# A change to a kernel

A Trainium2 kernel in Tile for eight cores. Each change is traced through the code before it is run; then its result is given, and at the end why.

## The inputs

From the reference program:

~~~python
D_MODEL = 1024
BATCH = 1
SEQ = 256
DEPTH = 2
GRID_W = 64
CTX_LEN = 256
EPS = 1e-6
N_MOD = 9
MIX_W = D_MODEL
POOL_W = MIX_W // 4
GLA_W = MIX_W // 4
ATT_W = MIX_W // 4
FNET_W = MIX_W - POOL_W - GLA_W - ATT_W
POOL_WINDOWS = (2, 4, 8, 16)
POOL_GW = POOL_W // len(POOL_WINDOWS)
GLA_HEADS = 4
GLA_DV = GLA_W // GLA_HEADS
GLA_DK = GLA_DV // 2
GLA_RANK = 16
GLA_TAU = 16.0
GLA_CHUNK = 64
ATT_HD = 64
ATT_QH = ATT_W // ATT_HD
ATT_KVH = 2
ATT_GROUP = ATT_QH // ATT_KVH
ROPE_FREQS = ATT_HD // 4
ROPE_THETA = 10000.0
Q_BLOCK = 128
FNET_HEADS = 4
FNET_HD = FNET_W // FNET_HEADS
D_FF = 2816
PROJ_SIZES = (POOL_W,
              GLA_HEADS * GLA_DK, GLA_HEADS * GLA_DK, GLA_W, GLA_RANK, GLA_RANK, GLA_W,
              ATT_QH * ATT_HD, ATT_KVH * ATT_HD, ATT_KVH * ATT_HD,
              FNET_W)
D_IN = sum(PROJ_SIZES)
kernel_name = 'hybrid_parallel_group_diffusion_block'
_drawn_inputs = setup_float32
def setup_float32(seed: int = 0) -> dict:
    key = jax.random.key(0)
    ks = jax.random.split(key, 24)
    f32 = jnp.float32
    L, D = DEPTH, D_MODEL
    def nrm(k, shape, s):
        return jax.random.normal(k, shape, f32) * s
    return {
        'x': nrm(ks[0], (BATCH, SEQ, D), 1.0),
        'c': nrm(ks[1], (BATCH, D), 1.0),
        'ctx': nrm(ks[2], (BATCH, CTX_LEN, D), 1.0),
        'c_ctx': nrm(ks[3], (D,), 1.0),
        'w_mod': nrm(ks[4], (L, D, N_MOD * D), 0.5 * D ** -0.5),
        'b_mod': nrm(ks[5], (L, N_MOD * D), 0.01),
        'norm_g': 1.0 + nrm(ks[6], (L, 3, D), 0.02),
        'ffn_wg': nrm(ks[7], (L, 2, D, D_FF), D ** -0.5),
        'ffn_wu': nrm(ks[8], (L, 2, D, D_FF), D ** -0.5),
        'ffn_wd': nrm(ks[9], (L, 2, D_FF, D), D_FF ** -0.5),
        'w_in': nrm(ks[10], (L, D, D_IN), D ** -0.5),
        'w_out': nrm(ks[11], (L, MIX_W, D), MIX_W ** -0.5),
        'pool_w': nrm(ks[12], (L, len(POOL_WINDOWS), POOL_GW, POOL_GW), POOL_GW ** -0.5),
        'pool_scale': 1.0 + nrm(ks[13], (L, POOL_W), 0.1),
        'gla_wa': nrm(ks[14], (L, 2, GLA_RANK, GLA_HEADS * GLA_DK), GLA_RANK ** -0.5),
        'gla_ba': nrm(ks[15], (L, 2, GLA_HEADS * GLA_DK), 0.1),
        'gla_norm': 1.0 + nrm(ks[16], (L, GLA_DV), 0.02),
        'att_qnorm': 1.0 + nrm(ks[17], (L, ATT_HD), 0.02),
        'att_knorm': 1.0 + nrm(ks[18], (L, ATT_HD), 0.02),
        'fnet_w': nrm(ks[19], (L, FNET_W, FNET_W), FNET_W ** -0.5),
        'final_norm': 1.0 + nrm(ks[20], (D,), 0.02),
    }
def setup_float32(seed=0):
    import zlib
    import numpy as np
    out = dict(_drawn_inputs(seed))
    spreads = {}
    factors = {'b_mod': 4.073,
     'norm_g': 5.725,
     'pool_scale': 2.929,
     'gla_ba': 8.0,
     'gla_norm': 8.0,
     'att_qnorm': 8.0,
     'att_knorm': 8.0,
     'final_norm': 2.955}
    for name, (base, spread) in spreads.items():
        noise = np.random.default_rng([zlib.crc32(name.encode()), seed]).standard_normal(out[name].shape)
        drawn = base * np.exp(spread * noise) if base else spread * noise
        out[name] = __import__('jax').numpy.asarray(drawn.astype(out[name].dtype))
    for name, factor in factors.items():
        out[name] = (out[name] * factor).astype(out[name].dtype)
    return out
def setup_inputs():
    return {k: jnp.asarray(v).astype(jnp.bfloat16) for k, v in setup_float32(0).items()}
~~~

## The kernel

This version passes the check below. Parts that the changes do not touch are left out, as marked.

~~~python
import heapq
import ml_dtypes
import numpy as np
from concourse import bass, mybir
from concourse.kernels.custom_comms.mesh import tile_mesh_einops_device
BF = mybir.dt.bfloat16
HF = mybir.dt.float16
HS = 64.0
F32 = mybir.dt.float32
I32 = mybir.dt.int32
ACT = mybir.ActivationFunctionType
ALU = mybir.AluOpType
AX = mybir.AxisListType
GROUPS = [list(range(8))]
EPS = 1e-6
EPS_HI = float(np.float32(EPS).astype(ml_dtypes.bfloat16))
EPS_LO = EPS - EPS_HI
ALLC = ("core_a", "core_b", "hbm")
FT = [(0, 128), (128, 128), (256, 96)]
STREAMS = ("C", "L")
def input_shard_spec():
    return {
# ... lines 23 to 103 left out
def kernel(tc, ins, outs, dbg=None):
# ... lines 105 to 107 left out
    with tc.sbuf_pool(name="cst", bufs=1) as cp, \
# ... lines 109 to 111 left out
        def const(shape, dt, name):
            return cp.tile(shape, dt, name=name)
        def bank(dt=F32, cols=512, parts=128):
            return pp.tile([parts, cols], dt, name="bank", tag="bank", bufs=8)
        def wtile(shape, name, bufs=2, dt=BF):
            return wp.tile(shape, dt, name=name, tag=name, bufs=bufs)
        def act(shape, dt, name, bufs=1):
            return ap.tile(shape, dt, name=name, tag=name, bufs=bufs)
        def dump(name, ap_):
            if dbg is not None:
                dbg(nc, name, ap_)
# ... lines 123 to 137 left out
        def wm_tile(k):
            l, lo, n, _ = wmods[k]
            wmods[k][3] = cp.tile([128, 8, n * 128], BF, name=f"wmod{k}", tag=f"wmod{k % 2}", bufs=1)
            return wmods[k][3]
        def wm_src(k):
            l, lo, n, _ = wmods[k]
            return ins["w_mod"][l, :, bass.ds(pid * (n * 128) + lo, n * 128)].rearrange("(c p) n -> p c n", p=128)
# ... lines 145 to 152 left out
        def mm(*args, **kw):
            last_pe[0] = nc.tensor.matmul(*args, **kw)
            return last_pe[0]
        def keep_warm(b, n, cols=256):
            for _ in range(n):
                nc.tensor.matmul(b[:, 0:cols], identh[:], big_warm[:, 0:cols], start=True, stop=True)
        def ld(out, in_):
            i = nc.sync.dma_start(out=out, in_=in_)
            if held[0] is not None:
                tc.add_manual_dep(i.ins, held[0].ins.name,
                                  mybir.DependencyInfo(mybir.DependencyClass.Sync, mybir.DependencyReason.DATA), reason="pace")
        def load_wmod(k):
            t, src = wm_tile(k), wm_src(k)
            n = 2 if wmods[k][2] == 3 else 4
            for h in range(n):
                w = 8 // n
                ld(out=t[:, w * h:w * h + w, :], in_=src[:, w * h:w * h + w, :])
                yield
# ... lines 171 to 206 left out
        def load_small():
            for dd in range(2):
                nc.scalar.dma_start(out=wa[16 * dd:16 * dd + 16, :, 32 * dd:32 * dd + 32], in_=ins["gla_wa"][:, dd].rearrange("l r k -> r l k"))
            nc.scalar.dma_start(out=ba[:], in_=ins["gla_ba"][:].rearrange("l d k -> l (d k)").unsqueeze(0))
            nc.scalar.dma_start(out=smallb[0:32, :], in_=ins["gla_norm"][:].rearrange("l v -> v l"))
            nc.scalar.dma_start(out=smallb[64:96, :], in_=ins["pool_scale"][:].rearrange("l v -> v l"))
            nc.scalar.dma_start(out=bd[0:64, :, 0:32], in_=ins["pool_w"][:, 0].rearrange("l c d -> c l d"))
            for k, name in enumerate(("att_qnorm", "att_knorm")):
                nc.scalar.dma_start(out=gq[:, :, k, :], in_=ins[name][:].partition_broadcast(128))
# ... lines 216 to 222 left out
            def cols(dst, lo, n):
                ld(out=dst, in_=w_in[:, bass.ds(lo, n) if not isinstance(lo, int) else slice(lo, lo + n)]
                                  .rearrange("(c p) n -> p c n", p=128))
# ... lines 226 to 316 left out
        def first_transposes():
            px = bank(BF, 1024)
            for c in range(8):
                nc.tensor.transpose(px[:, 64 * c:64 * c + 64], xrows[:, 128 * c:128 * c + 128], identb[0:64, 0:64])
            for s, name in enumerate(STREAMS):
                x[name] = const([128, 8, 32], F32, "x" + name)
                nc.vector.tensor_copy(x[name][:], px[:, 0:512].rearrange("p (c t) -> p c t", c=8)[:, :, 32 * s:32 * s + 32])
            pst = bank(BF, 1024)
            nc.tensor.transpose(pst[:, 0:16], stage[0:16, :], identb[0:16, 0:16])
            nc.scalar.activation(sc[:, 1, :], pst[:, 0:8], ACT.Silu)
            nc.scalar.activation(sc[:, 0, :], pst[:, 8:16], ACT.Silu)
        def gain_transposes():
            pn = bank(BF, 1024)
            nc.tensor.transpose(pn[:, 0:72], stage[:, :], identb[0:72, 0:72])
            nc.tensor.transpose(pn[:, 72:144], bst[:, 0, :], identb[0:72, 0:72])
            nc.tensor.transpose(pn[:, 144:216], bst[:, 1, :], identb[0:72, 0:72])
            nc.vector.tensor_copy(gains[:], pn[:, 0:216])
        def bmod(l):
            return gains[:, 72 + 72 * l:144 + 72 * l]
        mod = [const([128, 72, 2], F32, f"mod{l}") for l in range(2)]
        mine_copy, last_dve = [None], [None]
        def compute_mod(k):
            l, lo, n, w = wmods[k]
            pm = bank()
            for b in range(n):
                for c in range(8):
                    mm(pm[:, 2 * b:2 * b + 2], w[:, c, 128 * b:128 * b + 128], sc[:, :, c],
                                     start=c == 0, stop=c == 7)
            mine = const([128, 2 * n], F32, f"modmine{k}")
            mine_copy[0] = nc.vector.tensor_copy(mine[:], pm[:, 0:2 * n])
            allm = const([128, 8, 2 * n], F32, f"modall{k}")
            tile_mesh_einops_device(tc, allm[:], mine[:], repeat="R p f -> S p R f", replica_groups=GROUPS, stream="M")
            wmods[k][3] = allm
        def finish_mod(k):
            l, lo, n, allm = wmods[k]
            b0 = lo // 128
            nc.vector.tensor_tensor(mod[l][:, b0:b0 + 8 * n, :], allm[:].rearrange("p r (b s) -> p (r b) s", s=2),
                                    bmod(l)[:, b0:b0 + 8 * n].unsqueeze(2).broadcast_to([128, 8 * n, 2]), op=ALU.add)
        A = [const([128, 3, 8, 2], F32, f"A{l}") for l in range(2)]
        G = [const([128, 3, 8, 2], F32, f"G{l}") for l in range(2)]
        def parts(l):
            return mod[l][:].rearrange("p (j k c) s -> p j k c s", j=3, k=3)
        def scales(l, js):
            gn = gains[:, 16 + 24 * l:40 + 24 * l].rearrange("p (j c) -> p j c", j=3)[:, js]
            for k in range(js.stop - js.start):
                j = js.start + k
                last_dve[0] = nc.vector.scalar_tensor_tensor(A[l][:, j], parts(l)[:, j, 1], 1.0,
                                               gn[:, k].unsqueeze(2).broadcast_to([128, 8, 2]), op0=ALU.add, op1=ALU.mult)
        def gates(l, js):
            for j in range(js.start, js.stop):
                nc.vector.tensor_scalar(G[l][:, j], parts(l)[:, j, 2], 1.0 if j == 1 else 0.5 * HS, None, op0=ALU.mult)
        def mods(l, j, s):
            si = STREAMS.index(s)
            return A[l][:, j, :, si], parts(l)[:, j, 0, :, si]
        def gate_of(l, j, s):
            return G[l][:, j, :, STREAMS.index(s)]
        def bc_t(v8):
            return v8.unsqueeze(2).broadcast_to([128, 8, 32])
        def bc_c(v32):
            return v32.unsqueeze(1).broadcast_to([128, 8, 32])
        def rsqrt(v, tag, T, by_act):
            n = v.shape[1]
            y = act([128, n], F32, "ny" + tag)
            if by_act:
                nc.scalar.activation(y[:], v, ACT.Ln)
                yield T + 0.3
                nc.scalar.activation(y[:], y[:], ACT.Exp, scale=-0.5)
                yield T + 0.6
            else:
                h = act([128, n], I32, "nh" + tag)
                nc.vector.tensor_scalar(h[:], v.bitcast(I32), 1, None, op0=ALU.logical_shift_right)
                yield T + 0.2
                nc.vector.tensor_scalar(y[:].bitcast(I32), h[:], -1.0, 1597463007.0, op0=ALU.mult, op1=ALU.add)
                u, q = act([128, n], F32, "nu" + tag), act([128, n], F32, "nq" + tag)
                yield T + 0.4
                nc.vector.tensor_tensor(u[:], y[:], v, op=ALU.mult)
                yield T + 0.65
                nc.vector.tensor_tensor(u[:], u[:], y[:], op=ALU.mult)
                yield T + 0.9
                nc.vector.tensor_scalar(q[:], u[:], 0.375, -1.25, op0=ALU.mult, op1=ALU.add)
                yield T + 1.15
                nc.vector.tensor_tensor(u[:], u[:], q[:], op=ALU.mult)
                yield T + 1.4
                nc.vector.scalar_tensor_tensor(y[:], u[:], 1.875, y[:], op0=ALU.add, op1=ALU.mult)
                yield T + 1.6
            return y
        def norm_stats(s, T, by_act):
            sq = act([128, 8, 32], BF, "sq" + s)
            nc.scalar.activation(sq[:], x[s][:], ACT.Square)
            yield T + 0.4
            ps = bank()
            mm(ps[:, 0:32], ones2[:], epsr[:, 0:32], start=True, stop=False)
            for c in range(8):
                mm(ps[:, 0:32], onesd[:], sq[:, c, :], start=False, stop=c == 7)
            yield T + 0.8
            return (yield from rsqrt(ps[:, 0:32], s, T + 0.8, by_act))
        full, got, hids = {}, {}, {}
        SCF = 3
        def pieces(s, l, j, kind):
            return 2
        def gather(s, h, p=0, n=1):
            if p == 0:
                full[s] = []
            f = act([128, 8 // n, 8, 32], HF, f"full{n}{p}" + s)
            full[s].append(f)
            tile_mesh_einops_device(tc, f[:], h, repeat="R p c t -> S p c R t", replica_groups=GROUPS, stream=s + "AB"[p])
        begun = []
        def norm_begin(cs):
            if not begun:
                begun.extend([act([128, 8, 32], BF, "sqL"), act([128, 8, 32], F32, "xaL"), bank()])
                mm(begun[2][:, 0:32], ones2[:], epsr[:, 0:32], start=True, stop=False)
            sq, xa, ps = begun
            nc.scalar.activation(sq[:, cs], x["L"][:, cs], ACT.Square)
            nc.vector.tensor_tensor(xa[:, cs], x["L"][:, cs], mods(1, 2, "L")[0][:, cs].unsqueeze(2).broadcast_to([128, 4, 32]), op=ALU.mult)
            for c in range(cs.start, cs.stop):
                mm(ps[:, 0:32], onesd[:], sq[:, c, :], start=False, stop=c == 7)
        def norm_gather(s, l, j, T, by_act):
            a, sh = mods(l, j, s)
            if (s, l, j) == ("L", 1, 2):
                xa = begun[1]
                r = yield from rsqrt(begun[2][:, 0:32], s, T + 0.8, by_act)
            else:
                xa = act([128, 8, 32], F32, "xa" + s)
                nc.vector.tensor_tensor(xa[:], x[s][:], bc_t(a), op=ALU.mult)
                r = yield from norm_stats(s, T, by_act)
            n = pieces(s, l, j, "ag")
            w = 8 // n
            for p in range(n):
                cs = slice(w * p, w * p + w)
                nc.vector.tensor_tensor(xa[:, cs], xa[:, cs], r[:].unsqueeze(1).broadcast_to([128, w, 32]), op=ALU.mult)
                if n == 1:
                    yield T + (1.8 if by_act else 2.85)
                h = act([128, w, 32], HF, f"h{n}{p}" + s)
                nc.vector.tensor_tensor(h[:], xa[:, cs], sh[:, cs].unsqueeze(2).broadcast_to([128, w, 32]), op=ALU.add)
                gather(s, h[:], p, n)
        def scatter(s, gate, mats, T, nfill=0, npc=1, alone=False):
            w = 8 // npc
            part = [act([128, w, 8, 32], HF, f"part{npc}{p}" + s) for p in range(npc)]
            got[s] = []
            n, early = len(mats), 3
            pds = {}
            def products(oc, ks):
                if oc not in pds:
                    pds[oc] = bank()
                for k in ks:
                    lhs, rhs = mats[k]
                    mm(pds[oc][:, 0:256], lhs(oc), rhs, start=k == 0, stop=k == n - 1)
            if nfill:
                pds[0] = bank()
                keep_warm(pds[0], nfill)
            for oc in range(early):
                products(oc, range(n - 1))
            if nfill:
                pds[early] = bank()
                keep_warm(pds[early], nfill)
            yield T + 0.131 * (n - 1) * early
            for oc in range(8):
                products(oc, range(n - 1, n) if oc < early else range(n))
                yield T + 0.131 * ((n - 1) * max(early, oc + 1) + oc + 1)
                src = pds[oc][:, 0:256].rearrange("p (s t) -> p s t", s=8)
                dst = part[oc // w][:, oc % w, :, :]
                if oc % (2 if alone else 3):
                    nc.scalar.activation(dst, src, ACT.Copy, scale=gate[:, oc:oc + 1])
                else:
                    nc.vector.tensor_scalar(dst, src, gate[:, oc:oc + 1], None, op0=ALU.mult)
                if oc % w == w - 1:
                    g = act([128, 8, w, 32], HF, f"got{npc}{oc // w}" + s)
                    got[s].append(g)
                    tile_mesh_einops_device(tc, g[:], part[oc // w][:],
                                            rearrange="R p c S t -> S p R c t", replica_groups=GROUPS, stream=s + "AB"[oc // w])
        def reduce_dve(s, T):
            n = len(got[s])
            w = 8 // n
            for p, g in enumerate(got[s]):
                t4, t2 = act([128, 4, w, 32], HF, f"t4{p}" + s), act([128, 2, w, 32], HF, f"t2{p}" + s)
                t1 = act([128, w, 32], F32, f"t1{p}" + s)
                nc.vector.tensor_tensor(t4[:], g[:, 0:4], g[:, 4:8], op=ALU.add)
                nc.vector.tensor_tensor(t2[:], t4[:, 0:2], t4[:, 2:4], op=ALU.add)
                nc.vector.tensor_tensor(t1[:], t2[:, 0], t2[:, 1], op=ALU.add)
                cs = slice(w * p, w * p + w)
                nc.vector.tensor_tensor(x[s][:, cs], x[s][:, cs], t1[:], op=ALU.add)
                yield T + 1.1 * (p + 1)
        def reduce_add(s, T, nfill=0, after=None, late=1.1):
            n = len(got[s])
            xs, c = x[s][:].rearrange("p c t -> p (c t)"), 256 // n
            for p, g in enumerate(got[s]):
                ps = bank()
                keep_warm(ps, nfill if p else 0)
                for r in range(8):
                    mm(ps[:, 0:c], identh[:], g[:, r, :, :].rearrange("p c t -> p (c t)"), start=r == 0, stop=r == 7)
                if p and after is not None:
                    after(slice(0, 4))
                if p == n - 1:
                    yield T + late
                cs = slice(c * p, c * p + c)
                nc.vector.tensor_tensor(xs[:, cs], xs[:, cs], ps[:, 0:c], op=ALU.add)
            if after is not None:
                after(slice(4, 8))
            yield T + 1.5
        fin = []
        def final_begin(cs):
            xa, xs = act([128, 4, 32], F32, f"xf{cs.start}"), x["L"][:, cs]
            sq = act([128, 4, 32], BF, f"sqf{cs.start}")
            nc.scalar.activation(sq[:], xs, ACT.Square)
            nc.vector.tensor_tensor(xa[:], xs, final_g[:, cs].unsqueeze(2).broadcast_to([128, 4, 32]), op=ALU.mult)
            if not fin:
                fin.extend([[bank(parts=32) for _ in range(4)], bank(parts=32)])
                mm(fin[1][:, 0:1], epsr[:, 0:32], ones2[:, 0:1], start=True, stop=False)
            for c in range(4):
                mm(fin[1][:, 0:1], sq[:, c, :], onesd[:, 0:1], start=False, stop=cs.start + c == 7)
            for c in range(4):
                nc.tensor.transpose(fin[0][(cs.start + c) // 2][:, 128 * (c % 2):128 * (c % 2) + 128], xa[:, c, :], ident32)
        def ffn(s, l, j, T):
            wg, wu, wd = ffnw[l, j]
            hid, h = act([128, 3, 256], HF, "hid" + s), full[s]
            for f, (lo, m) in enumerate(FT):
                pg = bank()
                if f == 0 and (l, j) == (1, 1):
                    keep_warm(pg, 12)
                pu = pg[0:m, 256:512]
                if f == 0 and (l, j) == (1, 1):
                    pu = bank()[0:m, 0:256]
                    for cs in (range(4), range(4, 8)):
                        for o, w in ((pg[0:m, 0:256], wg), (pu, wu)):
                            for c in cs:
                                mm(o, w[:, c, lo:lo + m], flat(h, c), start=c == 0, stop=c == 7)
                for g, w in ((0, wg), (1, wu)) if (f, l, j) != (0, 1, 1) else ():
                    for c in range(8):
                        mm(pg[0:m, 256 * g:256 * g + 256], w[:, c, lo:lo + m], flat(h, c), start=c == 0, stop=c == 7)
                    yield T + 2.3 * f + 1.15 * g + (0.75 if f == 2 and g == 1 else 1.15)
                sg = act([128, 256], F32, "sg" + s)
                nc.scalar.activation(sg[0:m, :], pg[0:m, 0:256], ACT.Silu)
                nc.vector.scalar_tensor_tensor(hid[0:m, f, :], sg[0:m, :], 1.0 / HS, pu, op0=ALU.mult, op1=ALU.mult)
            yield T + 7.1
            gate = gate_of(l, 0 if j == 0 else 2, s)
            yield from scatter(s, gate, [(lambda oc, f=f, m=m: wd[0:m, f, 128 * oc:128 * oc + 128], hid[0:m, f, :])
                                         for f, (lo, m) in enumerate(FT)], T + 7.1, 0, pieces(s, l, j, "ffn"), (l, j) == (1, 1))
            R = T + (11.9 if (s, j) == ("L", 0) else 13.4)
            yield R
            if (s, l, j) in [('C', 1, 0), ('L', 1, 0), ('C', 0, 1), ('L', 0, 1)]:
                yield from reduce_dve(s, R + 0.0)
            else:
                yield from reduce_add(s, R, 3 if (l, j) == (1, 1) else 0, final_begin if (l, j) == (1, 1) else None)
            dump(f"x{l}{'ac'[j]}{s}", x[s])
        def flat(h, c):
            k = 8 // len(h)
            return h[c // k][:, c % k, :, :].rearrange("p r t -> p (r t)")
        FILL0 = {"C": 0, "L": 1}
        kt_keep, vv_keep = {}, {}
        big = {}
        for k, shp, dt in (("cn", [128, 2, 256], BF), ("sn", [128, 2, 256], BF), ("pool", [128, 2, 256], BF), ("mask", [128, 768], BF),
                           ("dec", [128, 12 * 128 + 4], HF), ("sel", [128, 256], HF), ("half", [128, 2], F32)):
            big[k] = const(shp, dt, "big_" + k)
        def load_big():
            ld(out=big["dec"][:], in_=consts["dec"][:])
            yield
            ld(out=big["mask"][:], in_=consts["mask"][:])
            ld(out=big["sel"][:], in_=consts["sel"][bass.ds(half * 128, 128), :])
            ld(out=big["half"][:], in_=consts["half"][bass.ds(half * 128, 128), :])
            yield
            ld(out=big["cn"][:], in_=consts["cn"][:].rearrange("(t p) n -> p t n", p=128))
            ld(out=big["sn"][:], in_=consts["sn"][:].rearrange("(t p) n -> p t n", p=128))
            ld(out=big["pool"][:], in_=consts["pool"][:].rearrange("h a b -> (h a) b")[bass.ds(head * 256, 256), :]
                              .rearrange("(t p) n -> p t n", p=128))
            yield
        rTs = {s: const([128, 256], HF, "rT" + s) for s in STREAMS}
        dup = const([128, 128], HF, "dup")
        nc.gpsimd.memset(dup[64:128, :], 0.0)
        for q in range(4):
            rows = slice(64 + 32 * (q // 2), 96 + 32 * (q // 2))
            nc.gpsimd.tensor_copy(dup[rows, 32 * q:32 * q + 32], identh[rows, rows])
        onesh = const([1, 128], HF, "onesh")
        nc.vector.memset(onesh[:], 1.0)
        ys = {s: const([128, 256], HF, "y" + s) for s in STREAMS}
        y2s = {s: const([128, 2, 128], HF, "y2" + s) for s in STREAMS}
        for s in STREAMS:
            nc.vector.memset(ys[s][32:64, :], 0.0)
            nc.vector.memset(y2s[s][64:128], 0.0)
        kz = {s: const([128, 2, 2, 64], HF, "kz" + s) for s in STREAMS}
        for s in STREAMS:
            nc.vector.memset(kz[s][:], 0.0)
        kz = {s: const([128, 2, 2, 64], HF, "kz" + s) for s in STREAMS}
        for s in STREAMS:
            nc.vector.memset(kz[s][:], 0.0)
        state = const([64, 9, 64], F32, "state")
        nc.vector.memset(state[:, 0, :], 0.0)
        def mix(s, l, with_out, T):
            m = mixw[l]
            wc, wt, h = m["wc"], m["wt"], full[s]
            lat = s == "L"
            def fill(b, n):
                keep_warm(b, n if l == 1 else n * FILL0[s] // 2)
            def cm(dst, lo, n):
                for c in range(8):
                    mm(dst, wc[:, c, lo:lo + n], flat(h, c), start=c == 0, stop=c == 7)
            def tm(t, cs=range(8)):
                for c in cs:
                    mm(p4v[:, t, :], flat(h, c)[:, 128 * t:128 * t + 128], wt[:, c, :], start=c == 0, stop=c == 7)
            p3 = bank()
            fill(p3, (8 if l == 0 else 0) if lat else 4)
            cm(p3[:, 0:256], 0, 128)
            yield T + 0.9
            rT = rTs[s]
            nc.scalar.copy(rT[:], p3[:, 0:256])
            p4 = bank()
            p4v = p4[:].rearrange("p (t n) -> p t n", t=2)
            front = lat and l == 1
            tm(0, range(4 if front else 8))
            yield T + (1.2 if front else 1.5)
            pz = bank()
            for t in range(2):
                mm(pz[:, 64 * t:64 * t + 64], rT[0:32, 128 * t:128 * t + 128], m["wa"], start=True, stop=False)
                mm(pz[:, 64 * t:64 * t + 64], onesh[:], m["ba"], start=False, stop=True)
            if with_out:
                eo = act([64, 256], F32, "eo" + s)[32:64, :]
                nc.gpsimd.tensor_scalar(eo, rT[32:64, :], 3e4, -43.0, op0=ALU.min, op1=ALU.max)
            p2, e0, e2, qk, kh = [None], act([128, 256], HF, "e0" + s), act([128, 256], F32, "e2" + s), act([128, 256], HF, "qk" + s), act([64, 256], HF, "kh" + s)
            qs = [act([64, 256], dt, f"qt{k}" + s) for k, dt in enumerate((BF, HF))]
            ks = [act([64, 256], dt, f"kt{k}" + s) for k, dt in enumerate((BF, HF))]
            def do_p2():
                p2[0] = bank()
                mm(p2[0][:, 0:256], dup[64:128, :], rT[64:128, :], start=True, stop=True)
            def do_qk():
                nc.scalar.activation(qk[:], p2[0][:, 0:256], ACT.Copy, scale=vec[:, 0:1])
            def do_e0():
                lo = 0 if with_out else 64
                nc.scalar.activation(e0[lo:128, :], pe0[lo:128, 0:256], ACT.Exp)
            def do_e2():
                nc.scalar.activation(e2[:], pe0[:, 256:512], ACT.Exp)
            def do_kh():
                nc.vector.tensor_tensor(kh[:], e0[64:128, :], qk[64:128, :], op=ALU.mult)
            def do_qs():
                nc.vector.scalar_tensor_tensor(qs[0][:], e2[0:64, :], 1e16, qk[0:64, :], op0=ALU.min, op1=ALU.mult)
            def do_ks():
                nc.vector.scalar_tensor_tensor(ks[0][:], e2[64:128, :], 1e16, qk[64:128, :], op0=ALU.min, op1=ALU.mult)
            if l == 1:
                do_p2()
            if front:
                tm(0, range(4, 8))
            yield T + 1.75
            ab = act([128, 128], F32, "ab" + s)
            if not with_out:
                tm(1, range(3))
                yield T + 3.2
            tm(1, range(0 if with_out else 3, 8))
            if not with_out:
                T += 2.8
            yield T + 1.8
            nc.scalar.activation(ab[:], pz[:, 0:128], ACT.Abs)
            yield T + 2.2
            nc.scalar.activation(ab[:], ab[:], ACT.Exp, scale=-1.0)
            yield T + 2.55
            nc.scalar.activation(ab[:], ab[:], ACT.Ln, bias=1.0)
            if front:
                do_qk()
            yield T + 2.7
            if l == 0:
                do_p2()
            yield T + 2.9
            ls = act([128, 128], HF, "ls" + s)
            nc.vector.scalar_tensor_tensor(ls[:], pz[:, 0:128], 0.0, ab[:], op0=ALU.min, op1=ALU.subtract)
            sq = act([128, 2, 128], F32, "asq" + s)
            nc.scalar.activation(sq[:], p4v[:, :, 0:128], ACT.Square)
            yield T + 3.2
            vv = act([128, 2, 128], HF, "vv" + s)
            vv_keep[s] = vv
            nc.scalar.copy(vv[:], p4v[:, :, 128:256])
            ss = act([128, 4], F32, "ass" + s)
            nc.vector.tensor_reduce(ss[:], sq[:].rearrange("p t (k d) -> p (t k) d", k=2), axis=AX.X, op=ALU.add)
            yield T + 3.5
            dmat = big["dec"][:, 0:1536].rearrange("p (g l i) -> p g l i", g=4, l=3)
            dtot = big["dec"][:, 1536:1540]
            pe0, pe1 = bank(), bank() if with_out else None
            for lv in range(3 if with_out else 1):
                for g in (2, 3, 0, 1) if with_out else (2, 3):
                    for t in range(2):
                        lt = ls[:, 64 * t + 32 * (g % 2):64 * t + 32 * (g % 2) + 32]
                        rows = slice(32 * g, 32 * g + 32)
                        dst = pe1[rows, 128 * t:128 * t + 128] if lv == 2 else pe0[rows, 256 * lv + 128 * t:256 * lv + 128 * t + 128]
                        mm(dst, lt, dmat[:, g, lv, :], start=True, stop=True, tile_position=(0, 32 * g))
                if lv == 0:
# ... lines 698 to 752 left out
            if with_out:
# ... lines 754 to 756 left out
                for o, a, b in ((qs[1], e1[0:64, :], qk[0:64, :]), (ks[1], e1[64:128, :], qk[64:128, :]), (q0, e0[0:64, :], qk[0:64, :])):
                    i = nc.gpsimd.tensor_tensor(o[:], a, b, op=ALU.mult)
                    if lat:
                        tc.add_manual_dep(i.ins, rot.ins.name, mybir.DependencyInfo(mybir.DependencyClass.Sync, mybir.DependencyReason.DATA),
# ... lines 761 to 802 left out
            def state_step(c):
                nc.vector.scalar_tensor_tensor(state[:, base + c + 1, :], state[:, base + c, :], dec[:, c:c + 1], kvv[:, c, :],
                                               op0=ALU.mult, op1=ALU.add)
            state_step(0)
            yield T + 6.1
            qkT = act([64, 384], HF, "qkT" + s)
            nq = 384 if with_out else 256
            nc.scalar.copy(qkT[:, 0:nq], pq[0:64, 0:nq])
            kt_keep[s] = qkT
            if not with_out:
                for c in range(1, 4):
                    yield T + 6.1 + 0.33 * c
                    state_step(c)
                return
            if l == 0:
                do_qs()
            state_step(1)
            yield T + 6.3
            pg = bank()
            for t in range(2):
                mm(pg[:, 96 * t:96 * t + 96], un[:, 128 * t:128 * t + 128], m["bd"], start=True, stop=True)
            yield T + 6.5
            if l == 0:
                do_ks()
            state_step(2)
            gg = act([128, 2, 96], HF, "gg" + s)
            nc.scalar.copy(gg[:].rearrange("p t n -> p (t n)"), pg[:, 0:192])
            yield T + 6.6
            srcs = ["L", "C"] if lat else ["C"]
            nk = 256 * len(srcs)
            psc = bank()
            fill(psc, 1)
            for i, so in enumerate(srcs):
                mm(psc[:, 256 * i:256 * i + 256], qkT[:, 256:384], kt_keep[so][:, 0:256], start=True, stop=True)
            nc.scalar.activation(eo, eo, ACT.Exp, scale=-1.0)
            yield T + 6.8
            state_step(3)
            yield T + 7.0
            nm = act([128, 1], F32, "nm" + s)
            nc.vector.tensor_reduce(nm[:], psc[:, 0:nk], axis=AX.X, op=ALU.max, negate=True)
            sb = act([64, 4, 64], HF, "sb" + s)
            nc.scalar.copy(sb[0:32, :, :], state[0:32, base:base + 4, :])
            nc.scalar.copy(sb[32:64, :, :], state[32:64, base:base + 4, :][:, ::-1, :])
            half_q = lambda a, dd: a.rearrange("p (c h i) -> p c h i", h=2, i=32)[:, :, 1 - dd, :]
            pas = [bank(), bank()]
            for dd in range(2):
                dk = slice(32 * dd, 32 * dd + 32)
                for t in range(2):
                    cols = slice(128 * t, 128 * t + 128)
                    mm(pas[dd][:, cols], ks[0][dk, cols], qs[0][dk, cols], start=True, stop=True)
            for dd in range(2):
                dk = slice(32 * dd, 32 * dd + 32)
                for t in range(2):
                    cols = slice(128 * t, 128 * t + 128)
                    mm(pas[dd][:, 256 + 64 * t:320 + 64 * t], ks[1][dk, cols], half_q(qs[1][dk, cols], dd), start=True, stop=True)
            py = bank()
            for t in range(2):
                mm(py[64:96, 0:256], gg[:, t, 0:32], big["pool"][:, t, :], start=t == 0, stop=t == 1, tile_position=(0, 64))
            for t in range(2):
                mm(py[96:128, 0:256], gg[:, t, 32:64], big["cn"][:, t, :], start=t == 0, stop=False, tile_position=(0, 96))
                mm(py[96:128, 0:256], gg[:, t, 64:96], big["sn"][:, t, :], start=False, stop=t == 1, tile_position=(0, 96))
            yield T + 7.5
            ams = []
            for dd in range(2):
                a = act([128, 384], HF, f"am{dd}" + s)
                nc.vector.tensor_tensor(a[:], pas[dd][:, 0:384], big["mask"][:, 384 * dd:384 * dd + 384], op=ALU.mult)
                ams.append(a)
            yield T + 7.7
            pr = act([128, 512], HF, "pr" + s)
            den = act([128, 1], F32, "den" + s)
            nc.scalar.activation(pr[:, 0:nk], psc[:, 0:nk], ACT.Exp, bias=nm[:], accum_out=den[:])
            yield T + 7.75
            nc.vector.reciprocal(den[:], den[:])
            dg = act([128, 128], HF, "dg" + s)
            nc.vector.tensor_scalar(dg[:], identh[:], den[:], None, op0=ALU.mult)
            yield T + 7.8
            nc.scalar.activation(eo, eo, ACT.Ln, bias=1.0)
            nc.scalar.activation(eo, eo, ACT.Exp, scale=-1.0)
            nc.gpsimd.tensor_tensor(eo, eo, rT[32:64, :], op=ALU.mult)
            yield T + 7.9
            po = bank()
            fill(po, 2)
            for c in range(4):
                mm(po[0:64, 64 * c:64 * c + 64], sb[:, c, :], q0[:, 64 * c:64 * c + 64], start=c == 0, stop=False,
                   skip_group_check=True)
            for dd in range(2):
                for t in range(2):
                    dst = po[0:64, 128 * t:128 * t + 128]
                    mm(dst, vv[:, t, 64:128], ams[dd][:, 128 * t:128 * t + 128], start=False, stop=False, skip_group_check=True)
                    mm(half_q(dst, dd), vv[:, t, 64:128], ams[dd][:, 256 + 64 * t:320 + 64 * t], start=False, stop=t == 1 and dd == 1,
                       skip_group_check=True)
            y = ys[s]
            if l == 0:
                nc.scalar.activation(y[64:128, :], py[64:128, 0:256], ACT.Copy, scale=m["small"][64:128, 0:1])
            yield T + 8.4
            ppt = bank()
            for k in range(nk // 128):
                mm(ppt[:, 128 * k:128 * k + 128], pr[:, 128 * k:128 * k + 128], dg[:], start=True, stop=True)
            yield T + 8.6
            osq = act([64, 256], BF, "osq" + s)
            nc.scalar.activation(osq[:], po[0:64, 0:256], ACT.Square)
            yield T + 8.9
            prT = act([128, 512], HF, "prT" + s)
            nc.scalar.copy(prT[:, 0:nk], ppt[:, 0:nk])
            yield T + 9.0
            pss = bank()
            fill(pss, 3 if l == 0 else 0)
            mm(pss[0:32, 0:256], ones64[:], osq[:], start=True, stop=True)
            yield T + 9.3
            rs = act([32, 256], F32, "rs" + s)
            nc.scalar.activation(rs[:], pss[0:32, 0:256], ACT.Ln, bias=eps_ap[0:32])
            yield T + 9.4
            pat = bank()
            fill(pat, 1)
            for k in range(nk // 128):
                mm(pat[0:64, 0:128], vv_keep[srcs[k // 2]][:, k % 2, 0:64],
                   prT[:, 128 * k:128 * k + 128], start=k == 0, stop=k == nk // 128 - 1)
            og = act([32, 256], F32, "og" + s)
            if l == 1:
                yield T + 9.6
                nc.vector.tensor_tensor(og[:], po[0:32, 0:256], eo, op=ALU.mult)
            yield T + 10.0
            y2 = y2s[s]
            nc.vector.tensor_tensor(y2[0:64], pat[0:64, 0:128].unsqueeze(1).broadcast_to([64, 2, 128]),
                                    big["half"][0:64, :].unsqueeze(2).broadcast_to([64, 2, 128]), op=ALU.mult)
            yield T + 10.2
            nc.scalar.activation(rs[:], rs[:], ACT.Exp, scale=-0.5)
            if l == 1:
                nc.scalar.activation(y[64:128, :], py[64:128, 0:256], ACT.Copy, scale=m["small"][64:128, 0:1])
            if l == 0:
                nc.vector.tensor_tensor(og[:], po[0:32, 0:256], eo, op=ALU.mult)
            yield T + 10.6
            nc.vector.scalar_tensor_tensor(y[0:32, :], rs[:], m["small"][0:32, 0:1], og[:], op0=ALU.mult, op1=ALU.mult)
            dump(f"y{l}{s}", y)
            wo, wo2 = m["wo"], m["wo2"]
            yield from scatter(s, gate_of(l, 1, s), [(lambda oc: wo2[:, 128 * oc:128 * oc + 128], y2[:].rearrange("p q t -> p (q t)")),
                                                     (lambda oc: wo[:, 128 * oc:128 * oc + 128], y[:])], T + 10.7, SCF if l == 1 else 2 * FILL0[s], pieces(s, l, 1, "mix"), l == 1)
            R = T + MIX - (6.2 if lat else 6.2)
            yield R
            if (s, l) in []:
                yield from reduce_dve(s, R + 0.0)
                return
            yield from reduce_add(s, R, 3 if l == 1 else 0, norm_begin if l == 1 else None, 1.1 if lat else 1.1)
            dump(f"x{l}b{s}", x[s])
        FFN, MIX, LAG = 21.6, 22.0, 10.8
        def table(T, name):
            yield T
            nc.scalar.preload_act_table_set(name)
        def stream(s):
            lat = s == "L"
            T = 22.0 + (LAG if lat else 0.0)
            yield T
            for l in range(2):
                yield from ffn(s, l, 0, T)
                T += FFN
                yield from norm_gather(s, l, 1, T - (8.1 if lat else 6.65), lat)
                if not lat and l == 0:
                    T += 2.0 + 0
                if l == 1 and not lat:
                    yield T
                    yield from mix(s, l, False, T)
                    return
                T -= 2.4 if lat and l == 0 else 2.0
                yield T
                yield from mix(s, l, True, T)
                T += MIX + (2.4 if lat and l == 0 else 0.0)
                yield from norm_gather(s, l, 2, T - (6.6 if lat and l == 0 else 4.8 if l else 4.8), not lat or l == 1)
                yield T
                yield from ffn(s, l, 1, T)
                T += FFN
                if l == 0:
                    yield from norm_gather(s, 1, 0, T - 6.65, False)
                    yield T
            pfs, pr = fin
            r = act([32, 1], F32, "rF")
            nc.scalar.activation(r[:], pr[:, 0:1], ACT.Ln)
            nc.scalar.activation(r[:], r[:], ACT.Exp, scale=-0.5)
            every = [cp.tile([32, 8, 512], BF, name=f"every{n}", tag=("wmod1", "wmod0")[n], bufs=1) for n in range(2)]
            for n in range(2):
                rows = act([32, 512], BF, f"rows{n}")
                nc.vector.tensor_scalar(rows[:, 0:256], pfs[2 * n][:, 0:256], r[:], None, op0=ALU.mult)
                nc.scalar.activation(rows[:, 256:512], pfs[2 * n + 1][:, 0:256], ACT.Copy, scale=r[:])
                tile_mesh_einops_device(tc, every[n][:], rows[:], repeat="R p f -> S p R f", replica_groups=GROUPS, stream="L" + "AB"[n])
            for n in range(2):
                (nc.sync, nc.scalar)[n].dma_start(out=outs[0][0][:, 512 * n:512 * n + 512].rearrange("(r p) f -> p r f", p=32), in_=every[n][:])
        def chain(*gens):
            for g in gens:
                yield from g
        def take(g, n):
            for _ in range(n):
                yield next(g, None)
        def loads():
            mix0, cst = load_mix(0), load_big()
            pieces = chain(load_wmod(1), take(mix0, 6), take(cst, 1), mix0, cst, load_ffn(0, 1), load_wmod(2), load_wmod(3),
                           load_ffn(1, 0), load_mix(1), load_ffn(1, 1))
            for T, n, dt in ((22.3, 4, .9), (26.6, 7, .9), (34.8, 5, .9), (48.3, 3, .9), (50.6, 6, .5), (59.5, 3, .6), (67.0, 4, .9), (77.5, 6, .9), (88.0, 6, .9), (98.5, 8, .9), (110.0, 9, .9)):
                for k in range(n):
                    yield T + dt * k
                    held[0] = last_pe[0]
                    next(pieces, None)
            for _ in pieces:
                pass
        def side():
            yield 29.0
            prep_mix(0)
            yield 31.0
            prep_mix(1)
            yield 33.0
            compute_mod(1)
            yield 36.6
            finish_mod(1)
            scales(0, slice(1, 3))
            yield 40.2
            gates(0, slice(1, 3))
            yield 42.0
            p = prep_out(0)
            for t in (43.4, 43.45, 66.9):
                next(p)
                yield t
            compute_mod(2)
            yield 76.0
            compute_mod(3)
            yield 79.0
            finish_mod(2)
            scales(1, slice(0, 1))
            yield 79.5
            gates(1, slice(0, 1))
            yield 90.0
            finish_mod(3)
            scales(1, slice(1, 3))
            gates(1, slice(1, 3))
            yield 109.0
            p = prep_out(1)
            for t in (112.05, 117.8, 120.55, 130.0):
                next(p)
                yield t
        ET = mybir.EngineType
        with tc.manual_schedule(engines={ET.PE, ET.Activation, ET.DVE, ET.SP}):
            first_transposes()
            sq = act([128, 2, 8, 32], BF, "sq2")
            for k, s in enumerate(STREAMS):
                nc.scalar.activation(sq[:, k], x[s][:], ACT.Square)
            ps = bank()
            mm(ps[:, 0:64], ones2[:], epsr[:], start=True, stop=False)
            for c in range(8):
                mm(ps[:, 0:64], onesd[:], sq[:, :, c, :], start=False, stop=c == 7)
            compute_mod(0)
            held[0] = mine_copy[0]
            for _ in range(2):
                next(first_ffn, None)
            gain_transposes()
            load_small()
            gen = rsqrt(ps[:, 0:64], "2", 0.0, False)
            while True:
                try:
                    next(gen)
                except StopIteration as e:
                    rstd = e.value
                    break
            xns = {}
            for k, s in enumerate(STREAMS):
                xns[s] = act([128, 8, 32], F32, "xa" + s)
                nc.vector.tensor_tensor(xns[s][:], x[s][:], bc_c(rstd[:, 32 * k:32 * k + 32]), op=ALU.mult)
            finish_mod(0)
            scales(0, slice(0, 1))
            for k, s in enumerate(STREAMS):
                a, sh = mods(0, 0, s)
                xn = xns[s]
                for p in range(2):
                    cs = slice(4 * p, 4 * p + 4)
                    nc.vector.tensor_tensor(xn[:, cs], xn[:, cs], a[:, cs].unsqueeze(2).broadcast_to([128, 4, 32]), op=ALU.mult)
                    h = act([128, 4, 32], HF, f"h2{p}" + s)
                    held[0] = nc.vector.tensor_tensor(h[:], xn[:, cs], sh[:, cs].unsqueeze(2).broadcast_to([128, 4, 32]), op=ALU.add)
                    gather(s, h[:], p, 2)
                if s == "C":
                    for _ in first_ffn:
                        pass
                    ld(out=c32[:], in_=const32[:])
            gates(0, slice(0, 1))
            for l in range(2):
                nc.vector.memset(wos[l][32:64, :], 0.0)
                nc.vector.memset(wo2s[l][64:128, :], 0.0)
            warm = bank()
            for _ in range(12):
                mm(warm[:], identh[:], big_warm[:], start=True, stop=True)
            todo, n = [], 0
            gens = [stream("C"), stream("L"), loads(), side(), table(40.3, "natural_log_exp_and_others"),
                    table(65.0, "silu_and_others"), table(105.6, "natural_log_exp_and_others"),
                    table(138.5, "silu_and_others"), table(150.2, "natural_log_exp_and_others")]
            for g in gens:
                heapq.heappush(todo, (next(g), n, g))
                n += 1
            while todo:
                t, k, g = heapq.heappop(todo)
                t2 = next(g, None)
                if t2 is not None:
                    heapq.heappush(todo, (t2, k, g))
~~~

## The check

Each version is built for the chip and then run in the instruction-level simulator with its race detector on. The run must end, and the outputs must be finite and agree with the reference within bounds. A version can fail by a data race, a semaphore race, a deadlock, NaN or inf, wrong values, a read of memory that it has not written, or a refusal by the build. The simulator fills memory that was never written with NaN and refuses most reads of bytes that still belong to an earlier tile. Tile gives a tile its slot at its first write; tiles of one tag take their slots in the order in which the code first writes them, while other ready work may be reordered; a deadlock over slots is found when the kernel is built.

## Change 1, to the kernel above

~~~diff
--- before.py
+++ after.py
@@ -495,7 +495,7 @@
                 nc.vector.tensor_tensor(t1[:], t2[:, 0], t2[:, 1], op=ALU.add)
                 cs = slice(w * p, w * p + w)
                 nc.vector.tensor_tensor(x[s][:, cs], x[s][:, cs], t1[:], op=ALU.add)
-                yield T + 1.1 * (p + 1)
+                yield T + 0.6 * (p + 1)
         def reduce_add(s, T, nfill=0, after=None, late=1.1):
             n = len(got[s])
             xs, c = x[s][:].rearrange("p c t -> p (c t)"), 256 // n
@@ -554,7 +554,7 @@
             R = T + (11.9 if (s, j) == ("L", 0) else 13.4)
             yield R
             if (s, l, j) in [('C', 1, 0), ('L', 1, 0), ('C', 0, 1), ('L', 0, 1)]:
-                yield from reduce_dve(s, R + 0.0)
+                yield from reduce_dve(s, R + -1.4)
             else:
                 yield from reduce_add(s, R, 3 if (l, j) == (1, 1) else 0, final_begin if (l, j) == (1, 1) else None)
             dump(f"x{l}{'ac'[j]}{s}", x[s])
@@ -940,7 +940,7 @@
             R = T + MIX - (6.2 if lat else 6.2)
             yield R
             if (s, l) in []:
-                yield from reduce_dve(s, R + 0.0)
+                yield from reduce_dve(s, R + -1.4)
                 return
             yield from reduce_add(s, R, 3 if l == 1 else 0, norm_begin if l == 1 else None, 1.1 if lat else 1.1)
             dump(f"x{l}b{s}", x[s])
@@ -1022,10 +1022,10 @@
             compute_mod(2)
             yield 76.0
             compute_mod(3)
-            yield 79.0
+            yield 77.6
             finish_mod(2)
             scales(1, slice(0, 1))
-            yield 79.5
+            yield 77.89999999999999
             gates(1, slice(0, 1))
             yield 90.0
             finish_mod(3)
~~~

### Trace

1. The hunks in order.
 - Hunk 1: the yield in `reduce_dve` goes from `T + 1.1 * (p + 1)` to `T + 0.6 * (p + 1)`. It governs where `t4/t2/t1` and `x[s]` work lands in the DVE order.
 - Hunk 2: `ffn` passes `R + -1.4` to `reduce_dve`, for C and L at (0,1) and (1,0).
 - Hunk 3: the same edit under `if (s, l) in []:`, in `mix`.
 - Hunk 4: in `side`, `finish_mod(2)` with `scales(1, slice(0, 1))` moves from 79.0 to 77.6, and `gates(1, slice(0, 1))` from 79.5 to about 77.9.
 - No shape, tag, index or operand changes.

2. Hunks 1 and 2: where the work lands. `yield R` comes first, so piece 0 is still emitted when the heap pops R. The next yields are R-0.8 and R-0.2, both below R, so the heap returns to this generator at once. Piece 1 and the head of `norm_gather` are therefore also emitted at R. Formerly piece 1 came at R+1.1 and the norm at R+2.2. Order inside a stream is unchanged; only interleaving with the other generators moves.

3. The values of R. C: T=22.0, +21.6=43.6, +2.0-2.0, +22.0=65.6, so R(C,0,1)=79.0. L: 32.8, 54.4, 52.0, 76.4, so R(L,0,1)=89.8. Then R(C,1,0)=87.2+13.4=100.6 and R(L,1,0)=98.0+11.9=109.9.

4. Does the earlier norm read a modulation not yet written? At 79.0 C runs `norm_gather(s, 1, 0, ...)`, whose `mods` reads `A[1][:, 0]` and `parts(1)`. With the old side time this would tie at 79.0. Hunk 4 puts `finish_mod(2)` and `scales(1, slice(0, 1))` at 77.6, before it. L at 89.8 is later still. At 100.6 and 109.9 the index is j=1, written by `scales(1, slice(1, 3))` at 90.0. The writers precede all four readers.

5. Is `finish_mod(2)` itself too early? It reads `wmods[2][3]`, which `compute_mod(2)` replaces with `allm` after the 66.9 yield. 77.6 follows both that and `compute_mod(3)` at 76.0. `allm` has its own name per k, and Tile orders the DVE read after the gather. `gates(1, slice(0, 1))` reads `mod[1]` after `finish_mod(2)`; G[1] is first used in the scatter of `ffn(s, 1, 0)`, past 87.2. That closes on names and order.

6. PSUM slots: all streams share `tag="bank", bufs=8`. `norm_stats` takes its bank at T+0.4.
 - C(0,1): T=80.55, bank at 80.95 instead of 81.2. L's `ffn` at 76.4 holds one `pg`, and takes its f=2 bank at 81.0, after f=1's Silu and multiply are emitted. Two or three are live.
 - L(0,1): 91.75 instead of 92.0; C's f=2 bank comes at 91.8. Same count.
 - C(1,0): 102.55 instead of 102.8; L's f=2 bank comes at 102.6. Same count.
 - L(1,0): 111.9 instead of 112.1. C's mix from 108.8 holds p4, pz and p2, so four with the norm bank.
 The scatters have drained earlier: C's last evacuation is 72.7+0.131·24=75.84, and L's (1,0) is about 108.2.

7. One swap touches left-out code: `prep_out(1)` resumes at 112.05, formerly just before L's norm bank and now just after. Its body is not printed. The norm bank's reader, `ACT.Ln`, is emitted at 112.3, soon after, and four printed banks leave room.

8. Can a DVE stall close a cycle? Piece 1 now waits for its `got` at R, holding back DVE work behind it. That transfer was launched from `part` written before R (by 75.84 for C), on every core alike, so it needs nothing emitted behind the waiting add. A stall costs time only. The `t4{p}`, `t2{p}` and `t1{p}` tags differ per piece, so piece 1 does not need piece 0's slots.

9. ACT tables and paced loads. Square moves to 79.0, 89.8 and 100.6 under the silu set loaded at 65.0, and to 109.9 under the set loaded at 105.6; in no case does it cross a `table` time. Loads near the moved matmuls are at 81.1, 91.6, 92.5 and 102.1. At 81.1 the last PE instruction is still L's f=2 matmul of 81.0, so `held` keeps pointing backwards.

10. Hunk 3 is dead, since the list is empty. Same-name tiles (`xa`, `sq`, `x[s]`) are reused only within a stream, whose order stands, and Tile sets the semaphores.

11. Weighing: no fault is found. The riskiest access is C's read of `A[1][:, 0]` at 79.0, closed by `yield 77.6` ahead of `finish_mod(2)` and its `scales`. The arithmetic is untouched, so the values should hold. The forecast is a pass, with small doubt from the unseen `prep_out`.

Verdict before the run: it passes the check (chance of passing: 95 in 100).

### Result

The version passed the check.

## Why change 1 passed

A near version read memory that it had not written, or went out of bounds:

~~~text
concourse.bass_interp.WorkerFailure: Worker process crashed during simulation: 3 (exit code 1), 8 (exit code 1)
Worker 3 raised RuntimeError: Attempt to read data for sbuf tensor A1_161 (id: 35) accessed memory that's uninitialized
(The other workers' errors are in this exception's `raised`, and on stderr.)
~~~

From that version to this one:

~~~diff
--- before.py
+++ after.py
@@ -1023,8 +1023,8 @@
             yield 76.0
             compute_mod(3)
-            yield 79.0
+            yield 77.6
             finish_mod(2)
             scales(1, slice(0, 1))
-            yield 79.5
+            yield 77.89999999999999
             gates(1, slice(0, 1))
             yield 90.0
~~~

The easiest place to break is C's first norm of layer 1. Before its first yield, `norm_gather` takes `A[1][:, 0]` through `mods(1, 0, "C")` and emits the multiply that reads it. After this change that happens on the pop of R=65.6+13.4=79.0, because the next yields, 78.2 and 78.8, lie below 79.0. `yield 77.6` puts `finish_mod(2)` and `scales(1, slice(0, 1))`, the writer, ahead of it.

The near version kept `yield 79.0`. `stream("C")` has heap index 0 and `side()` index 3, so at equal times C goes first, and the 78.2 and 78.8 yields keep it ahead through the read. Its message names A1 as uninitialized; the likely reader is `nc.vector.tensor_tensor(xa[:], x[s][:], bc_t(a), op=ALU.mult)`. In the original kernel the yields at 80.1 and 81.2 held C back until side had written.

The rule comes from the code: under `tc.manual_schedule` the heap order is the emission order, and a read emitted before its write has no producer to wait for. The message confirms that A1 was read before any write had reached it.

The trace in hindsight. The forecast was right, and step 4 decided it, naming both the writer and the line that saves the read. Recounted: R 79.0, 89.8, 100.6 and 109.9; banks at 80.95, 91.75, 102.55 and 111.9; last evacuation 72.7+3.144=75.844. Step 4 left the tie unresolved; heap index 0 against 3 resolves it for C, and the near run agrees. Step 7 rested on the unprinted body of `prep_out`, and the check settles that doubt for the simulator, along with the slot and stall questions of steps 6 and 8. The pass settles nothing about a chip (not run).

To carry over. When yield times that order emission in a heap are lowered, find the new pop time of each read that follows and check that its writer's generator pops earlier, breaking ties by the index in the heap entry.
